# A change to a kernel

A Trainium2 kernel in raw Bass. Each change is traced through the code before it is run; then its result is given, and at the end why.

## The inputs

From the reference program:

~~~python
D_MODEL = 1024
BATCH = 1
SEQ = 256
DEPTH = 1
HEAD_DIM = 64
NSA_HEADS = 8
NSA_GROUPS = 2
NSA_REP = NSA_HEADS // NSA_GROUPS
CMP_BLOCK = 32
CMP_STRIDE = 16
CMP_HIDDEN = 256
SEL_BLOCK = 64
SEL_TOPK = 16
NSA_WINDOW = 512
NSA_QBLOCK = 128
SWA_HEADS = 8
SWA_KV_HEADS = 2
SWA_REP = SWA_HEADS // SWA_KV_HEADS
SWA_WINDOW = 128
SWA_QBLOCK = 128
D_FF = 4 * D_MODEL
NUM_BUCKETS = 32
MAX_DISTANCE = 1024
N_BIAS_HEADS = NSA_HEADS + SWA_HEADS
RMS_EPS = 1e-6
NSA_Q_DIM = NSA_HEADS * HEAD_DIM
NSA_KV_DIM = NSA_GROUPS * HEAD_DIM
SWA_Q_DIM = SWA_HEADS * HEAD_DIM
SWA_KV_DIM = SWA_KV_HEADS * HEAD_DIM
IN_SIZES = (NSA_Q_DIM,) + (NSA_KV_DIM,) * 6 + (3 * NSA_HEADS, SWA_Q_DIM, SWA_KV_DIM, SWA_KV_DIM, D_MODEL, D_MODEL)
IN_DIM = int(sum(IN_SIZES))
IN_OFFSETS = tuple(int(o) for o in np.cumsum(IN_SIZES)[:-1])
EPS = 1e-6
POOL_WINDOWS = (2, 4, 8, 16)
POOL_GROUPS = 4
POOL_WIDTH = D_MODEL // 2
POOL_GROUP_DIM = POOL_WIDTH // POOL_GROUPS
DN_HEADS = 8
CONV_WIDTH = 4
def setup_inputs(seed=0):
    out = dict(first_inputs(seed))
    for name, value in second_inputs(seed + 1).items():
        if name != "x":
            out[name + "_2"] = value
    return out
def setup_inputs(seed=0):
    import zlib
    import numpy as np
    out = dict(_drawn_inputs(seed))
    spreads = {}
    factors = {'attn_sinks': 6.288, 'dn_norm_w_2': 4.043, 'ffn_norm_w_2': 2.957}
    for name, (base, spread) in spreads.items():
        noise = np.random.default_rng([zlib.crc32(name.encode()), seed]).standard_normal(out[name].shape)
        drawn = base * np.exp(spread * noise) if base else spread * noise
        out[name] = jnp.asarray(drawn.astype(out[name].dtype))
    for name, factor in factors.items():
        out[name] = (out[name] * factor).astype(out[name].dtype)
    return out
~~~

## The kernel

This version passes the check below. Parts that the changes do not touch are left out, as marked.

~~~python
import math
import numpy as np
import concourse.bass as bass
from concourse import mybir
from concourse.alu_op_type import AluOpType as ALU
F32 = mybir.dt.float32
U32 = mybir.dt.uint32
ACT = mybir.ActivationFunctionType
AX = mybir.AxisListType.X
P = 128
SEQ = 256
TT = SEQ // P
D = 1024
KC = D // P
HEADS = 8
HD = 64
CMP_BLOCK, CMP_STRIDE = 32, 16
N_CMP = (SEQ - CMP_BLOCK) // CMP_STRIDE + 1
D_FF = 4 * D
EPS = 1e-6
MASKED = -1e30
BIAS_ROW = 384
POOL_WINDOWS = (2, 4, 8, 16)
CONV_TAPS = 4
CHUNK = 64
N_CHUNKS = SEQ // CHUNK
LEVELS = 6
UNITS = TT * HEADS
N_KEYS = 128
TOPK = 16
SLAB = 4096
RING = 3
GATHER = 8
_c = 0
CONST = {}
for _name, _n in (("ident", P), ("ones", P), ("tri", P), ("strict_neg", P), ("chunk_ones", P),
# ... lines 37 to 41 left out
N_CONST = _c
_c = 0
PARAM = {}
# ... lines 45 to 48 left out
    PARAM[_name] = (_c, _n)
    _c += _n
N_PARAM = _c
N_SLABS = 54
def t5_bucket_bounds():
    first = list(range(16))
    for b in range(16, 32):
        first.append(math.ceil(16 * 64 ** ((b - 16) / 16) - 1e-6))
    return first
def shape_constants():
    out = np.zeros((P, N_CONST), np.float32)
    def put(name, a):
        lo, n = CONST[name]
        out[:, lo:lo + n] = np.asarray(a, np.float32).reshape(-1, n)
    i, j = np.arange(P)[:, None], np.arange(P)[None, :]
    same = (i // CHUNK) == (j // CHUNK)
    put("ident", np.eye(P))
    put("ones", np.ones((P, P)))
    put("tri", same & (i <= j))
    put("strict_neg", -1.0 * (same & (i > j)))
    put("chunk_ones", same)
    put("levels", np.stack([(i >> (k + 1) == j >> (k + 1)) & ((i >> k) & 1 == 1) & ((j >> k) & 1 == 0)
                            for k in range(LEVELS)], 1).reshape(P, -1))
    n = np.arange(16)
    t = (np.arange(TT)[None, :, None] * P + np.arange(P)[:, None, None])
    seen = (n * CMP_STRIDE + CMP_BLOCK - 1 <= t) & (n < N_CMP)
    put("cmp_neg", np.where(seen, 0.0, MASKED).reshape(P, -1))
    put("cmp_keep", seen.reshape(P, -1))
    put("head_diag", (np.arange(P)[:, None] // 16) == np.arange(HEADS)[None, :])
    count = np.stack([1.0 / np.minimum(np.arange(1, 17), w) for w in POOL_WINDOWS])
    put("inv_count", np.broadcast_to(count.reshape(1, -1), (P, 4 * 16)))
    put("inv_window", np.broadcast_to(1.0 / np.array(POOL_WINDOWS), (P, 4)))
    put("eps", np.full((P, 1), EPS))
    put("eps_dk", np.full((P, 1), EPS * 128))
    put("neg_half", np.full((P, 16), -0.5))
    put("iota", np.broadcast_to(n, (P, 16)))
    hot = np.zeros((P, 2, BIAS_ROW), np.float32)
    dist = 255 - np.arange(BIAS_ROW)
    bucket = np.searchsorted(np.array(t5_bucket_bounds()), np.maximum(dist, 0), side="right") - 1
    for table, limit in enumerate((10 ** 6, 128)):
        ok = (dist >= 0) & (dist < limit)
        hot[bucket[ok], table, np.arange(BIAS_ROW)[ok]] = 1.0
        hot[32, table, ~ok] = 1.0
    put("buckets", hot)
    return out
def build(nc, x, consts, params, gains, weights, expert_down, expert_up, out):
    def sb(name, shape, dt=F32):
        return nc.alloc_sbuf_tensor(name, shape, dt)
    cst = sb("constants", [P, N_CONST])
    par = sb("parameters", [P, N_PARAM])
    ring = sb("weight_ring", [P, RING, SLAB])
    h_tok = sb("residual", [P, TT, D])
# ... lines 101 to 103 left out
    WORK = 30240
    work = sb("work", [P, WORK])
    small = sb("small", [P, 384])
    psum = nc.alloc_psum_tensor("psum", [P, 8, 512], F32)
    bias_dram = nc.dram_tensor("bias_rows_dram", [2, HEADS, P, BIAS_ROW], F32)
    def C(name):
        lo, n = CONST[name]
        return cst[:, lo:lo + n]
    def PR(name):
        lo, n = PARAM[name]
        return par[:, lo:lo + n]
    def view(tensor, lo, *dims):
        n = int(np.prod(dims))
        names = [f"d{i}" for i in range(len(dims))]
        v = tensor[:, lo:lo + n]
        if len(dims) == 1:
            return v
        return v.rearrange(f"p ({' '.join(names)}) -> p {' '.join(names)}",
                           **{a: s for a, s in zip(names[1:], dims[1:])})
    def bc(ap, shape, axis):
        return ap.unsqueeze(axis).to_broadcast(shape)
# ... lines 125 to 153 left out
    X = view(work, 0, UNITS, P)
    XT = view(work, 2048, UNITS, P)
# ... lines 156 to 180 left out
    xn = view(work, 0, TT, D)
    q_peer = view(work, 2048, 16, SEQ)
    key_scores = view(work, 6144, UNITS, 2, N_KEYS)
    up_tail = view(work, 10240, 4, D)
    y_acc = view(work, 14336, TT, D)
    dot_junk = view(work, 16384, D)
    normed3 = view(work, 17408, TT, D)
    routing = 19456
    left = view(work, routing, 2, N_KEYS)
    cand = view(work, routing + 256, 16, 16)
    cand_left = view(work, routing + 512, 256)
# ... lines 192 to 197 left out
    pos_i = view(work, routing + 1408, 2, 16).bitcast(U32)
    pos_f = view(work, routing + 1440, 2, 16)
    picked = view(work, routing + 1472, 2, 16)
    expert = view(work, routing + 1504, 2, 16).bitcast(U32)
    expert_later = view(work, routing + 1680, 2, 16).bitcast(U32)
    gate_e = view(work, routing + 1536, 3, 16)
    gate_s = view(work, routing + 1584, 3, 2)
    dots = view(work, routing + 1600, 2, 16)
    acts = view(work, routing + 1632, 2, 16)
    coef = view(work, routing + 1664, 2, 16)
    diags = view(work, routing + 1712, GATHER, P)
    ring_flat = ring[:, :, :].rearrange("p a b -> p (a b)")
    down_rows = view(ring_flat, 0, GATHER, D)
    def up_row(s):
        return ring_flat[:, (8 + s) * D:(9 + s) * D] if s < 4 else up_tail[:, s - 4, :]
    row_max = small[:, 0:8]
    neg_max = small[:, 8:16]
    denom = small[:, 16:24]
# ... lines 216 to 238 left out
    def S(name):
        if name not in sems:
            sems[name] = nc.alloc_semaphore(name)
        return sems[name]
    bank_full = [nc.alloc_semaphore(f"bank{b}_full") for b in range(8)]
    bank_free = [nc.alloc_semaphore(f"bank{b}_free") for b in range(8)]
    slab_in = [nc.alloc_semaphore(f"slab{r}_loaded") for r in range(RING)]
    down_in = [nc.alloc_semaphore(f"down_row{s}_loaded") for s in range(GATHER)]
    up_in = [nc.alloc_semaphore(f"up_row{s}_loaded") for s in range(GATHER)]
    filled = {}
    fills = [0] * 8
    slab_last = []
    def full(eng, name, bank=0):
        b, n = filled[name, bank]
        eng.wait_ge(bank_full[b], n)
        return psum[:, b, :]
    def freeing(eng):
        def free(ins, name, bank=0):
            b, n = filled[name, bank]
            ins.then_inc(bank_free[b], 1)
            eng.wait_ge(bank_free[b], n)
        return free
    signalled = {}
    def landed(eng, name):
        signalled[name] = signalled.get(name, 0) + 1
        eng.wait_ge(S(name), signalled[name])
    def drained(eng, name, bank=0):
        b, n = filled[name, bank]
        eng.wait_ge(bank_free[b], n)
    ATT = ((0, 1), (1, 1), (2, 1), (0, 0), (1, 0), (2, 0))
    def att_banks(t):
        return 4 if t else 2
    block = nc.Block()
    with block as block:
        @block.tensor
        def _(pe):
            next_bank = [0]
            slab_n = [0]
            def open_bank(name, i=0):
                b = next_bank[0]
                next_bank[0] = (b + 1) % 8
                if fills[b]:
                    pe.wait_ge(bank_free[b], fills[b])
                fills[b] += 1
                filled[name, i] = (b, fills[b])
                return psum[:, b, :]
            def close_bank(ins, name, i=0):
                ins.then_inc(bank_full[filled[name, i][0]], 1)
            def take_slab():
                n = slab_n[0]
                slab_n[0] += 1
                pe.wait_ge(slab_in[n % RING], 16 * (n // RING + 1))
                return ring[:, n % RING, :]
            def slab_read(name, i=0):
                slab_last.append(filled[name, i])
            def mm(o, l, r, start=True, stop=True):
                return nc.tensor.matmul(o, l, r, start=start, stop=stop)
            ident = C("ident")
            def transposes(name, src, n_banks=4):
                for i in range(n_banks):
                    ps = open_bank(name, i)
                    for a in range(2):
                        for t in range(TT):
                            c = 2 * i + a
                            ins = nc.tensor.transpose(ps[:, a * SEQ + t * P:a * SEQ + (t + 1) * P],
                                                      src[:, t, c * P:(c + 1) * P], ident)
                    close_bank(ins, name, i)
            def feature_major(name, moving, kcs, groups=4, last=True):
                w = take_slab().rearrange("p (k n) -> p k n", k=kcs)
                n_banks = (groups + 1) // 2
                for i in range(n_banks):
                    ps = open_bank(name, i)
                    for a in range(min(2, groups - 2 * i)):
                        f = (2 * i + a) * P
                        for k in range(kcs):
                            ins = mm(ps[:, a * SEQ:(a + 1) * SEQ], w[:, k, f:f + P], moving[:, k, :], k == 0, k == kcs - 1)
                    close_bank(ins, name, i)
                slab_read(name, n_banks - 1)
# ... lines 317 to 442 left out
            def up_proj(name, src, kcs):
                w = take_slab().rearrange("p (k n) -> p k n", k=kcs)
                for i in range(4):
                    ps = open_bank(name, i)
                    for a in range(2):
                        f = (2 * i + a) * P
                        for k in range(kcs):
                            ins = mm(ps[:, a * SEQ:(a + 1) * SEQ], w[:, k, f:f + P], src[:, k, :], k == 0, k == kcs - 1)
                    close_bank(ins, name, i)
                slab_read(name, 3)
# ... lines 453 to 499 left out
            def square_sums(s):
                pe.wait_ge(S("squares_ready"), s + 1)
                for i in range(2):
                    ps = open_bank(f"ssq{s}", i)
                    for a in range(2):
                        ins = mm(ps[:, a * SEQ:(a + 1) * SEQ], C("ones"), square_buf[:, s % 2, 2 * i + a, :])
                    close_bank(ins, f"ssq{s}", i)
# ... lines 507 to 653 left out
                drained(pe, "ffn_T", i)
            for s in range(4):
                feature_major(f"query{s}", uT, KC)
            keys = take_slab().rearrange("p (a n) -> p a n", n=N_KEYS)
            for s in range(4):
                for i in range(2):
                    drained(pe, f"query{s}", i)
            for t in range(TT):
                for i in range(4):
                    ps = open_bank(f"key_scores{t}", i)
                    for a in range(4):
                        hh = 4 * i + a
                        ins = mm(ps[:, a * P:(a + 1) * P], q_peer[:, hh, t * P:(t + 1) * P], keys[:, hh, :])
                    close_bank(ins, f"key_scores{t}", i)
            for t in range(TT):
                for i in range(4):
                    drained(pe, f"key_scores{t}", i)
            def up_step(n, par, first):
                if not first:
                    pe.wait_ge(S("y_added"), n - 1)
                for i in range(TOPK):
                    s = i % GATHER
                    pe.wait_ge(S("diag_ready"), n * TOPK + i + 1)
                    pe.wait_ge(up_in[s], n * 32 + (16 if i < GATHER else 32))
                    for half in range(2):
                        ins = mm(psum[:, 2 * par + half, :], diags[:, s, :], up_row(s)[:, half * 512:(half + 1) * 512],
                                 i == 0, i == TOPK - 1)
                    ins.then_inc(S("up_used"), 1)
            up_step(0, 0, True)
            up_step(1, 1, True)
            for m in range(1, 7):
                up_step(m * 2, 0, False)
                up_step(m * 2 + 1, 1, False)
            up_step(14, 0, False)
            up_step(15, 1, False)
        @block.vector
        def _(dve):
            free = freeing(dve)
            chained = [0]
            V = nc.vector
            def settle(ins):
                chained[0] += 1
                ins.then_inc(S("vector_chain"), 1)
                dve.wait_ge(S("vector_chain"), chained[0])
            def normalise(n, width, src, dst, gain=None):
                for t in range(TT):
                    last = V.tensor_tensor_reduce(out=sq_scratch(n), in0=src[:, t, :], in1=src[:, t, :], scale=1.0, scalar=0.0,
                                                  op0=ALU.mult, op1=ALU.add, accum_out=stat[:, 0, n, t:t + 1])
                    settle(last)
                V.tensor_scalar(stat[:, 1, n, 0:TT], stat[:, 0, n, 0:TT], 1.0 / width, EPS, ALU.mult, ALU.add)\
                    .then_inc(S("variance_ready"), 1)
                landed(dve, "variance_ready")
                dve.wait_ge(S("rstd_ready"), n + 1)
                for t in range(TT):
                    r = stat[:, 2, n, t:t + 1]
                    if gain is None:
                        last = V.tensor_scalar(dst[:, t, :], src[:, t, :], r, None, ALU.mult)
                    else:
                        last = V.scalar_tensor_tensor(out=dst[:, t, :], in0=src[:, t, :], scalar=r, in1=gain, op0=ALU.mult, op1=ALU.mult)
                return last
            def sq_scratch(n):
                return dot_junk if n >= 6 else (work[:, 28256:29280] if n == 4 else sq_junk)
            def drain_T(name, gain):
                g = PR(gain)
                for i in range(4):
                    ps = full(dve, name, i)
                    free(V.tensor_tensor(uT[:, 2 * i:2 * i + 2, :], ps.rearrange("p (a n) -> p a n", a=2),
                                         bc(g[:, 2 * i:2 * i + 2], [P, 2, SEQ], 2), ALU.mult), name, i)
# ... lines 722 to 895 left out
            def l2_scale(s):
                for i in range(2):
                    drained(dve, f"ssq{s}", i)
                settle(V.reciprocal(norm_buf, norm_buf))
                V.tensor_tensor(post[:, 4 * s:4 * s + 4, :], post[:, 4 * s:4 * s + 4, :], norm_buf, ALU.mult)\
                    .then_inc(S("normalised_ready"), 1)
                landed(dve, "normalised_ready")
# ... lines 903 to 984 left out
                V.tensor_tensor(XT[:, u, :], level_L[:, G % 2, :, :], bc(C("ident"), [P, 4, P], 1), ALU.add)
                ps = full(dve, "level0", G).rearrange("p (a n) -> p a n", a=4)
                free(V.tensor_tensor(X[:, u, :], ps, bc(C("ident"), [P, 4, P], 1), ALU.add), "level0", G)
# ... lines 988 to 1062 left out
                    free(V.tensor_tensor(hcol, ps, hcol, ALU.add), "mix_out", i)
                    drained(dve, "mix_out", i)
            dve.wait_ge(S("gains_loaded"), 32)
            normalise(6, D, h_tok, xn, gain_bc[:, 0, :]).then_inc(S("normed_ready"), 1)
            landed(dve, "normed_ready")
            def route(n, par, chain):
                for half in range(2):
                    values = key_scores_of(n, half)
                    chain(V.max(top_v[:, half, 0:8], values))
                    chain(V.match_replace(left[:, half, :], top_v[:, half, 0:8], values, -3e38))
                    chain(V.max(top_v[:, half, 8:16], left[:, half, :]))
                    V.max_index(top_i[:, half, 0:8], top_v[:, half, 0:8], values)
                    chain(V.max_index(top_i[:, half, 8:16], top_v[:, half, 8:16], left[:, half, :]))
                V.tensor_copy(top_f, top_i)
                chain(V.tensor_tensor(cand, bc(top_v[:, 0, :], [P, 16, 16], 2), bc(top_v[:, 1, :], [P, 16, 16], 1), ALU.add))
                cf = cand.rearrange("p a b -> p (a b)")
                chain(V.max(best_v[:, 0:8], cf))
                chain(V.match_replace(cand_left, best_v[:, 0:8], cf, -3e38))
                chain(V.max(best_v[:, 8:16], cand_left))
                V.max_index(best_pos[:, 0:8], best_v[:, 0:8], cf)
                chain(V.max_index(best_pos[:, 8:16], best_v[:, 8:16], cand_left))
                V.tensor_scalar(gate_e[:, par, :], best_v, best_v[:, 0:1], None, ALU.subtract)
                V.tensor_scalar(pos_i[:, 0, :], best_pos, 4, None, ALU.logical_shift_right)
                chain(V.tensor_scalar(pos_i[:, 1, :], best_pos, 15, None, ALU.bitwise_and))
                chain(V.tensor_copy(pos_f, pos_i))
                for half in range(2):
                    last = V.tensor_tensor(hot[:, half, :, :], bc(pos_f[:, half, :], [P, 16, 16], 2), bc(C("iota"), [P, 16, 16], 1), ALU.is_equal)
                chain(last)
                for half in range(2):
                    last = V.tensor_tensor(hot[:, half, :, :], hot[:, half, :, :], bc(top_f[:, half, :], [P, 16, 16], 1), ALU.mult)
                chain(last)
                chain(V.reduce_sum(picked, hot, AX))
                return V.scalar_tensor_tensor(out=expert[:, par, :], in0=picked[:, 0, :], scalar=float(N_KEYS), in1=picked[:, 1, :],
                                              op0=ALU.mult, op1=ALU.add)
            ks_flat = work[:, 6144:6144 + UNITS * 2 * N_KEYS]
            def key_scores_of(n, half):
                if isinstance(n, int):
                    return key_scores[:, n, half, :]
                return ks_flat[:, bass.ds(n * (2 * N_KEYS) + half * N_KEYS, N_KEYS)]
            def tile_rows(flat, t, lo, size):
                if isinstance(t, int):
                    return flat[:, t * D + lo:t * D + lo + size]
                return flat[:, bass.ds(t * D + lo, size)]
            xn_flat = work[:, 0:TT * D]
            y_flat = work[:, 14336:14336 + TT * D]
            for t in range(TT):
                for i in range(4):
                    drained(dve, f"key_scores{t}", i)
            settle(V.memset(y_flat, 0.0))
            class Chain:
                def __init__(self, sem, base):
                    self.sem, self.base, self.n = sem, base, 0
                def __call__(self, ins):
                    self.n += 1
                    ins.then_inc(self.sem, 1)
                    dve.wait_ge(self.sem, self.base + self.n)
            ROUTE_CHAIN = 18
            def do_route(n, par):
                chain = Chain(S("route_chain"), n * ROUTE_CHAIN)
                route(n, par, chain).then_inc(S("routed"), 1)
                landed(dve, "routed")
                assert chain.n == ROUTE_CHAIN, chain.n
            def do_dots(n, par, t):
                for i in range(TOPK):
                    s = i % GATHER
                    dve.wait_ge(down_in[s], n * 32 + (16 if i < GATHER else 32))
                    if i >= 1:
                        dve.wait_ge(S("dots_done"), n * TOPK + i)
                    V.tensor_tensor_reduce(out=dot_junk, in0=tile_rows(xn_flat, t, 0, D), in1=down_rows[:, s, :], scale=1.0, scalar=0.0,
                                           op0=ALU.mult, op1=ALU.add, accum_out=dots[:, par, i:i + 1]).then_inc(S("dots_done"), 1)
                    landed(dve, "dots_done")
            def do_coefs(n, par):
                chain = Chain(S("coef_chain"), n * 2)
                dve.wait_ge(S("gate_exp_ready"), n + 1)
                chain(V.reciprocal(gate_s[:, par, 1:2], gate_s[:, par, 0:1]))
                dve.wait_ge(S("gelu_ready"), n + 1)
                chain(V.tensor_scalar(acts[:, par, :], acts[:, par, :], gate_s[:, par, 1:2], None, ALU.mult))
                V.tensor_copy(expert_later[:, par, :], expert[:, par, :])
                V.tensor_tensor(coef[:, par, :], acts[:, par, :], gate_e[:, par, :], ALU.mult).then_inc(S("coef_ready"), 1)
                landed(dve, "coef_ready")
            def do_y(n, par, t):
                dve.wait_ge(S("up_used"), (n + 1) * TOPK)
                for half in range(2):
                    y = tile_rows(y_flat, t, half * 512, 512)
                    last = V.tensor_tensor(y, psum[:, 2 * par + half, :], y, ALU.add)
                last.then_inc(S("y_added"), 1)
                landed(dve, "y_added")
            do_route(0, 0)
            do_route(1, 1)
            do_dots(0, 0, 0)
            do_coefs(0, 0)
            def step(n, par, t_next, t_prev, first=False, routes=True, more=True):
                if routes:
                    do_route(n + 2, par)
                if not first:
                    do_y(n - 1, 1 - par, t_prev)
                if more:
                    do_dots(n + 1, 1 - par, t_next)
                    do_coefs(n + 1, 1 - par)
            step(0, 0, 0, 0, first=True)
            step(1, 1, 0, 0)
            for m in range(1, 7):
                step(m * 2, 0, m // 4, (m - 1) // 4)
                step(m * 2 + 1, 1, (m + 1) // 4, m // 4)
            step(14, 0, 1, 1, routes=False)
            step(15, 1, 1, 1, routes=False, more=False)
            do_y(15, 1, 1)
            dve.wait_ge(S("y_added"), UNITS)
            for t in range(TT):
                last = V.tensor_tensor(h_tok[:, t, :], h_tok[:, t, :], y_acc[:, t, :], ALU.add)
            settle(last)
            normalise(7, D, h_tok, normed3, gain_bc[:, 1, :]).then_inc(S("result_ready"), 1)
            landed(dve, "result_ready")
        @block.scalar
        def _(act):
            free = freeing(act)
            A = nc.scalar
            def copy(out_, in_, scale=1.0):
                return A.activation(out_, in_, ACT.Copy, scale=scale)
            act.dma_start(cst[:, :], consts).then_inc(S("constants_loaded"), 16)
            act.dma_start(par[:, :], params).then_inc(S("parameters_loaded"), 16)
            for table in range(2):
                if table:
# ... lines 1186 to 1220 left out
            def att_probs_T(n):
                for b in range(att_banks(ATT[n][1])):
                    ps = full(act, f"probs_T{n}", b)
                    free(copy(probs_T[:, b * 512:(b + 1) * 512], ps), f"probs_T{n}", b)
            def drain_gate(name, dst, s, func=ACT.Sigmoid):
                for i in range(2):
                    ps = full(act, name, i)
                    free(A.activation(dst[:, 4 * s + 2 * i:4 * s + 2 * i + 2, :].rearrange("p a n -> p (a n)"), ps, func), name, i)
# ... lines 1229 to 1283 left out
            def drain_qkv(s):
                for i in range(2):
                    ps = full(act, f"qkv{s}", i)
                    c = 4 * s + 2 * i
                    free(copy(pre[:, c:c + 2, 3:3 + SEQ], ps.rearrange("p (a n) -> p a n", a=2)), f"qkv{s}", i)
            def silu(s):
                act.wait_ge(S("conv_ready"), s + 1)
                a = post[:, 4 * s:4 * s + 4, :].rearrange("p a n -> p (a n)")
                A.activation(a, a, ACT.Silu).then_inc(S("silu_ready"), 1)
                landed(act, "silu_ready")
            def norms(s):
                if s:
                    act.wait_ge(S("normalised_ready"), s)
                for i in range(2):
                    ps = full(act, f"ssq{s}", i)
                    q = s >= 2
                    free(A.activation(norm_buf[:, 2 * i:2 * i + 2, :].rearrange("p a n -> p (a n)"), ps, ACT.Sqrt,
                                      bias=C("eps_dk") if q else C("eps"), scale=128.0 if q else 1.0), f"ssq{s}", i)
# ... lines 1302 to 1376 left out
            for i in range(4):
                ps = full(act, "ffn_T", i)
                free(copy(uT[:, 2 * i:2 * i + 2, :].rearrange("p a n -> p (a n)"), ps), "ffn_T", i)
            for s in range(4):
                for i in range(2):
                    ps = full(act, f"query{s}", i)
                    free(copy(q_peer[:, 4 * s + 2 * i:4 * s + 2 * i + 2, :].rearrange("p a n -> p (a n)"), ps), f"query{s}", i)
            for t in range(TT):
                for i in range(4):
                    ps = full(act, f"key_scores{t}", i)
                    a = key_scores[:, t * HEADS + 2 * i:t * HEADS + 2 * i + 2, :, :].rearrange("p u a n -> p (u a n)")
                    free(copy(a, ps), f"key_scores{t}", i)
            def gate_exp(n, par):
                act.wait_ge(S("routed"), n + 1)
                A.activation(gate_e[:, par, :], gate_e[:, par, :], ACT.Exp, accum_out=gate_s[:, par, 0:1]).then_inc(S("gate_exp_ready"), 1)
                landed(act, "gate_exp_ready")
            def gelu(n, par):
                act.wait_ge(S("dots_done"), (n + 1) * TOPK)
                A.activation(acts[:, par, :], dots[:, par, :], ACT.Gelu).then_inc(S("gelu_ready"), 1)
                landed(act, "gelu_ready")
            def diagonals(n, par, first=False):
                act.wait_ge(S("coef_ready"), n + 1)
                for i in range(TOPK):
                    if not first or i >= GATHER:
                        act.wait_ge(S("up_used"), n * TOPK + i - GATHER + 1)
                    A.activation(diags[:, i % GATHER, :], C("ident"), ACT.Copy, scale=coef[:, par, i:i + 1]).then_inc(S("diag_ready"), 1)
                    landed(act, "diag_ready")
            def step(n, par, first=False, routes=True, more=True):
                if routes:
                    gate_exp(n + 2, par)
                diagonals(n, par, first)
                if more:
                    gelu(n + 1, 1 - par)
            gate_exp(0, 0)
            gate_exp(1, 1)
            gelu(0, 0)
            step(0, 0, first=True)
            step(1, 1)
            for m in range(1, 7):
                step(m * 2, 0)
                step(m * 2 + 1, 1)
            step(14, 0, routes=False)
            step(15, 1, routes=False, more=False)
        @block.gpsimd
        def _(pool):
            free = freeing(pool)
            G_ = nc.gpsimd
            def rstd(n, width=TT):
                pool.wait_ge(S("variance_ready"), n + 1)
                G_.tensor_tensor(stat[:, 2, n, 0:width], stat[:, 1, n, 0:width], C("neg_half")[:, 0:width], ALU.pow)\
                    .then_inc(S("rstd_ready"), 1)
                landed(pool, "rstd_ready")
            pool.wait_ge(S("constants_loaded"), 16)
            for n in range(5):
                rstd(n)
            for s in range(4):
                pool.wait_ge(S("silu_ready"), s + 1)
                if s >= 2:
                    full(pool, f"ssq{s - 2}", 1)
# ... lines 1436 to 1464 left out
            rstd(6)
            def gather(table, dst, index, sem):
                G_.indirect_dma_start(out=dst, out_offset=None, in_=table,
                                      in_offset=bass.IndirectOffsetOnAxis(ap=index, axis=0)).then_inc(sem, 16)
            def down(n, par, i, first=False):
                if i == 0:
                    pool.wait_ge(S("routed"), n + 1)
                if not first or i >= GATHER:
                    pool.wait_ge(S("dots_done"), n * TOPK + i - GATHER + 1)
                gather(expert_down, down_rows[:, i % GATHER, :], expert[:, par, i:i + 1], down_in[i % GATHER])
            def up(n, par, i, first=False):
                if i == 0:
                    pool.wait_ge(S("coef_ready"), n + 1)
                if not first or i >= GATHER:
                    pool.wait_ge(S("up_used"), n * TOPK + i - GATHER + 1)
                gather(expert_up, up_row(i % GATHER), expert_later[:, par, i:i + 1], up_in[i % GATHER])
            def step(n, par, first=False, more=True):
                for i in range(TOPK):
                    up(n, par, i, first)
                    if more:
                        down(n + 1, 1 - par, i)
            for i in range(TOPK):
                down(0, 0, i, first=True)
            step(0, 0, first=True)
            step(1, 1)
            for m in range(1, 7):
                step(m * 2, 0)
                step(m * 2 + 1, 1)
            step(14, 0)
            step(15, 1, more=False)
            rstd(7)
        @block.sync
        def _(sp):
            sp.dma_start(h_tok[:, :, :], x.rearrange("(t p) d -> p t d", p=P)).then_inc(S("x_loaded"), 16)
            for n in range(N_SLABS):
                if n >= RING:
                    b, v = slab_last[n - RING]
                    if b == "mlp":
                        sp.wait_ge(S("mlp_out_slab_read"), v)
                    else:
                        sp.wait_ge(bank_full[b], v)
                sp.dma_start(ring[:, n % RING, :], weights[n]).then_inc(slab_in[n % RING], 16)
                if n == 3:
                    sp.dma_start(gain_bc[:, :, :], gains[0:2].unsqueeze(0).to_broadcast([P, 2, D])).then_inc(S("gains_loaded"), 16)
                if n == 40:
                    sp.wait_ge(S("residual_updated"), 2)
                    sp.dma_start(gain_bc[:, :, :], gains[2:4].unsqueeze(0).to_broadcast([P, 2, D])).then_inc(S("gains_loaded"), 16)
            sp.wait_ge(S("result_ready"), 1)
            sp.dma_start(out.rearrange("(t p) d -> p t d", p=P), normed3).then_inc(S("result_stored"), 16)
            sp.wait_ge(S("result_stored"), 16)
def lay_out(a):
    w1 = a["w_in"][0]
    w2 = a["w_in_2"][0]
    def slab(w, k=KC):
        w = np.pad(w, ((0, 0), (0, SLAB // k - w.shape[1])))
        return w.reshape(k, P, -1).transpose(1, 0, 2).reshape(P, -1)
# ... lines 1521 to 1524 left out
    slabs = [
        slab(paired(0)),
        slab(np.concatenate([at(768, 128), at(1024, 128), at(1816, 128)], 1)),
        slab(np.concatenate([at(896, 128), at(1152, 128), at(1944, 128), at(1280, 24)], 1)),
        slab(paired(1304)),
        slab(at(2072, 512)), slab(at(2584, 512)),
# ... lines 1531 to 1539 left out
    cols = [k0, k0 + 512, q0, q0 + 512, v0, v0 + 512, 0, z0, z0 + 512, ga0, ga0 + 512, gb0, gb0 + 512]
# ... lines 1541 to 1544 left out
    slabs += [slab(a["peer_w_query_2"][0][:, s * 512:(s + 1) * 512]) for s in range(4)]
    keys = np.stack([a["peer_keys_1_2"][0], a["peer_keys_2_2"][0]], 1)
    keys = keys.reshape(16, N_KEYS, P).transpose(2, 0, 1).reshape(P, -1)
    slabs.append(np.pad(keys, ((0, 0), (0, SLAB - keys.shape[1]))))
    assert len(slabs) == N_SLABS
    par = np.zeros((P, N_PARAM), np.float32)
    def put(name, v):
        lo, n = PARAM[name]
        v = np.asarray(v)
        par[:v.shape[0], lo:lo + n] = v.reshape(v.shape[0], n)
# ... lines 1555 to 1572 left out
    put("pool_w", a["pool_w_2"][0].transpose(1, 0, 2))
    gains = np.stack([a["norm_mix_post"][0], a["norm_mlp_post"][0], a["ffn_norm_w_2"][0], a["final_norm_w_2"]])
    return {
        "x": a["x"][0], "constants": shape_constants(), "parameters": par, "gains": gains, "weights": np.stack(slabs),
        "expert_down": a["peer_down_2"][0], "expert_up": a["peer_up_2"][0],
    }
def kernel(**inputs):
    import concourse.bacc as bacc
    from concourse.bass_utils import run_bass_kernel_spmd
    arrays = {k: np.ascontiguousarray(v) for k, v in lay_out({k: np.asarray(v) for k, v in inputs.items()}).items()}
    nc = bacc.Bacc("TRN2", target_bir_lowering=False, num_devices=1)
    args = [nc.dram_tensor(f"{name}_dram", v.shape, mybir.dt.from_np(v.dtype), kind="ExternalInput").ap()
            for name, v in arrays.items()]
    out = nc.dram_tensor("out_dram", (SEQ, D), F32, kind="ExternalOutput").ap()
    build(nc, *args, out)
    r = run_bass_kernel_spmd(nc, [{f"{name}_dram": v for name, v in arrays.items()}], core_ids=[0])
    return r.results[0]["out_dram"].reshape(1, SEQ, D)
~~~

## The check

Each version is built for the chip and then run in the instruction-level simulator with its race detector on. The run must end, and the outputs must be finite and agree with the reference within bounds. A version can fail by a data race, a semaphore race, a deadlock, NaN or inf, wrong values, a read of memory that it has not written, or a refusal by the build. The simulator fills memory that was never written with NaN and refuses most reads of bytes that still belong to an earlier tile.

## Change 1, to the kernel above

~~~diff
--- before.py
+++ after.py
@@ -30,7 +30,9 @@
 TOPK = 16
 SLAB = 4096
 RING = 3
-GATHER = 8
+DOWN_ROWS = 8
+UP_ROWS = 4
+DIAGS = 8
 _c = 0
 CONST = {}
 for _name, _n in (("ident", P), ("ones", P), ("tri", P), ("strict_neg", P), ("chunk_ones", P),
@@ -49,7 +51,7 @@
     PARAM[_name] = (_c, _n)
     _c += _n
 N_PARAM = _c
-N_SLABS = 54
+N_SLABS = 53
 def t5_bucket_bounds():
     first = list(range(16))
     for b in range(16, 32):
@@ -91,7 +93,7 @@
         hot[32, table, ~ok] = 1.0
     put("buckets", hot)
     return out
-def build(nc, x, consts, params, gains, weights, expert_down, expert_up, out):
+def build(nc, x, consts, params, gains, weights, keys_in, expert_down, expert_up, out):
     def sb(name, shape, dt=F32):
         return nc.alloc_sbuf_tensor(name, shape, dt)
     cst = sb("constants", [P, N_CONST])
@@ -181,11 +183,12 @@
     xn = view(work, 0, TT, D)
     q_peer = view(work, 2048, 16, SEQ)
     key_scores = view(work, 6144, UNITS, 2, N_KEYS)
-    up_tail = view(work, 10240, 4, D)
-    y_acc = view(work, 14336, TT, D)
+    up_rows = view(work, 10240, UP_ROWS, D)
+    keys = view(work, 14336, 16, N_KEYS)
     dot_junk = view(work, 16384, D)
-    normed3 = view(work, 17408, TT, D)
-    routing = 19456
+    normed3 = view(work, 2048, TT, D)
+    routing = 17408
+    down_rows = view(work, 20480, DOWN_ROWS, D)
     left = view(work, routing, 2, N_KEYS)
     cand = view(work, routing + 256, 16, 16)
     cand_left = view(work, routing + 512, 256)
@@ -198,18 +201,13 @@
     pos_i = view(work, routing + 1408, 2, 16).bitcast(U32)
     pos_f = view(work, routing + 1440, 2, 16)
     picked = view(work, routing + 1472, 2, 16)
-    expert = view(work, routing + 1504, 2, 16).bitcast(U32)
-    expert_later = view(work, routing + 1680, 2, 16).bitcast(U32)
+    expert = view(work, routing + 1744, 4, 16).bitcast(U32)
     gate_e = view(work, routing + 1536, 3, 16)
     gate_s = view(work, routing + 1584, 3, 2)
     dots = view(work, routing + 1600, 2, 16)
     acts = view(work, routing + 1632, 2, 16)
     coef = view(work, routing + 1664, 2, 16)
-    diags = view(work, routing + 1712, GATHER, P)
-    ring_flat = ring[:, :, :].rearrange("p a b -> p (a b)")
-    down_rows = view(ring_flat, 0, GATHER, D)
-    def up_row(s):
-        return ring_flat[:, (8 + s) * D:(9 + s) * D] if s < 4 else up_tail[:, s - 4, :]
+    diags = view(work, routing + 1824, DIAGS, P)
     row_max = small[:, 0:8]
     neg_max = small[:, 8:16]
     denom = small[:, 16:24]
@@ -243,8 +241,8 @@
     bank_full = [nc.alloc_semaphore(f"bank{b}_full") for b in range(8)]
     bank_free = [nc.alloc_semaphore(f"bank{b}_free") for b in range(8)]
     slab_in = [nc.alloc_semaphore(f"slab{r}_loaded") for r in range(RING)]
-    down_in = [nc.alloc_semaphore(f"down_row{s}_loaded") for s in range(GATHER)]
-    up_in = [nc.alloc_semaphore(f"up_row{s}_loaded") for s in range(GATHER)]
+    down_in = [nc.alloc_semaphore(f"down_row{s}_loaded") for s in range(DOWN_ROWS)]
+    up_in = [nc.alloc_semaphore(f"up_row{s}_loaded") for s in range(UP_ROWS)]
     filled = {}
     fills = [0] * 8
     slab_last = []
@@ -654,38 +652,30 @@
                 drained(pe, "ffn_T", i)
             for s in range(4):
                 feature_major(f"query{s}", uT, KC)
-            keys = take_slab().rearrange("p (a n) -> p a n", n=N_KEYS)
-            for s in range(4):
+                if s == 0:
+                    pe.wait_ge(S("keys_loaded"), 16)
                 for i in range(2):
                     drained(pe, f"query{s}", i)
+                for t in range(TT):
+                    ps = open_bank(f"key_scores{s}", t)
+                    for a in range(4):
+                        hh = 4 * s + a
+                        ins = mm(ps[:, a * P:(a + 1) * P], q_peer[:, hh, t * P:(t + 1) * P], keys[:, hh, :])
+                    close_bank(ins, f"key_scores{s}", t)
             for t in range(TT):
-                for i in range(4):
-                    ps = open_bank(f"key_scores{t}", i)
-                    for a in range(4):
-                        hh = 4 * i + a
-                        ins = mm(ps[:, a * P:(a + 1) * P], q_peer[:, hh, t * P:(t + 1) * P], keys[:, hh, :])
-                    close_bank(ins, f"key_scores{t}", i)
-            for t in range(TT):
-                for i in range(4):
-                    drained(pe, f"key_scores{t}", i)
-            def up_step(n, par, first):
-                if not first:
-                    pe.wait_ge(S("y_added"), n - 1)
+                for half in range(2):
+                    open_bank("y", 2 * t + half)
+            def up_step(n, t, first=False, last=False):
                 for i in range(TOPK):
-                    s = i % GATHER
+                    s = i % UP_ROWS
                     pe.wait_ge(S("diag_ready"), n * TOPK + i + 1)
-                    pe.wait_ge(up_in[s], n * 32 + (16 if i < GATHER else 32))
+                    pe.wait_ge(up_in[s], 16 * ((n * TOPK + i) // UP_ROWS + 1))
                     for half in range(2):
-                        ins = mm(psum[:, 2 * par + half, :], diags[:, s, :], up_row(s)[:, half * 512:(half + 1) * 512],
-                                 i == 0, i == TOPK - 1)
+                        ins = mm(psum[:, filled["y", 2 * t + half][0], :], diags[:, i % DIAGS, :], up_rows[:, s, half * 512:(half + 1) * 512],
+                                 first and i == 0, last and i == TOPK - 1)
                     ins.then_inc(S("up_used"), 1)
-            up_step(0, 0, True)
-            up_step(1, 1, True)
-            for m in range(1, 7):
-                up_step(m * 2, 0, False)
-                up_step(m * 2 + 1, 1, False)
-            up_step(14, 0, False)
-            up_step(15, 1, False)
+            for n in range(UNITS):
+                up_step(n, n % 2, first=n < TT, last=n >= UNITS - TT)
         @block.vector
         def _(dve):
             free = freeing(dve)
@@ -1067,7 +1057,7 @@
             landed(dve, "normed_ready")
             def route(n, par, chain):
                 for half in range(2):
-                    values = key_scores_of(n, half)
+                    values = key_scores[:, n, half, :]
                     chain(V.max(top_v[:, half, 0:8], values))
                     chain(V.match_replace(left[:, half, :], top_v[:, half, 0:8], values, -3e38))
                     chain(V.max(top_v[:, half, 8:16], left[:, half, :]))
@@ -1092,23 +1082,8 @@
                     last = V.tensor_tensor(hot[:, half, :, :], hot[:, half, :, :], bc(top_f[:, half, :], [P, 16, 16], 1), ALU.mult)
                 chain(last)
                 chain(V.reduce_sum(picked, hot, AX))
-                return V.scalar_tensor_tensor(out=expert[:, par, :], in0=picked[:, 0, :], scalar=float(N_KEYS), in1=picked[:, 1, :],
+                return V.scalar_tensor_tensor(out=expert[:, n % 4, :], in0=picked[:, 0, :], scalar=float(N_KEYS), in1=picked[:, 1, :],
                                               op0=ALU.mult, op1=ALU.add)
-            ks_flat = work[:, 6144:6144 + UNITS * 2 * N_KEYS]
-            def key_scores_of(n, half):
-                if isinstance(n, int):
-                    return key_scores[:, n, half, :]
-                return ks_flat[:, bass.ds(n * (2 * N_KEYS) + half * N_KEYS, N_KEYS)]
-            def tile_rows(flat, t, lo, size):
-                if isinstance(t, int):
-                    return flat[:, t * D + lo:t * D + lo + size]
-                return flat[:, bass.ds(t * D + lo, size)]
-            xn_flat = work[:, 0:TT * D]
-            y_flat = work[:, 14336:14336 + TT * D]
-            for t in range(TT):
-                for i in range(4):
-                    drained(dve, f"key_scores{t}", i)
-            settle(V.memset(y_flat, 0.0))
             class Chain:
                 def __init__(self, sem, base):
                     self.sem, self.base, self.n = sem, base, 0
@@ -1119,16 +1094,17 @@
             ROUTE_CHAIN = 18
             def do_route(n, par):
                 chain = Chain(S("route_chain"), n * ROUTE_CHAIN)
+                drained(dve, f"key_scores{n // 4}", n % 2)
                 route(n, par, chain).then_inc(S("routed"), 1)
                 landed(dve, "routed")
                 assert chain.n == ROUTE_CHAIN, chain.n
             def do_dots(n, par, t):
                 for i in range(TOPK):
-                    s = i % GATHER
-                    dve.wait_ge(down_in[s], n * 32 + (16 if i < GATHER else 32))
+                    s = i % DOWN_ROWS
+                    dve.wait_ge(down_in[s], 16 * ((n * TOPK + i) // DOWN_ROWS + 1))
                     if i >= 1:
                         dve.wait_ge(S("dots_done"), n * TOPK + i)
-                    V.tensor_tensor_reduce(out=dot_junk, in0=tile_rows(xn_flat, t, 0, D), in1=down_rows[:, s, :], scale=1.0, scalar=0.0,
+                    V.tensor_tensor_reduce(out=dot_junk, in0=xn[:, t, :], in1=down_rows[:, s, :], scale=1.0, scalar=0.0,
                                            op0=ALU.mult, op1=ALU.add, accum_out=dots[:, par, i:i + 1]).then_inc(S("dots_done"), 1)
                     landed(dve, "dots_done")
             def do_coefs(n, par):
@@ -1137,39 +1113,25 @@
                 chain(V.reciprocal(gate_s[:, par, 1:2], gate_s[:, par, 0:1]))
                 dve.wait_ge(S("gelu_ready"), n + 1)
                 chain(V.tensor_scalar(acts[:, par, :], acts[:, par, :], gate_s[:, par, 1:2], None, ALU.mult))
-                V.tensor_copy(expert_later[:, par, :], expert[:, par, :])
+                if n >= 2:
+                    dve.wait_ge(S("diag_ready"), (n - 1) * TOPK)
                 V.tensor_tensor(coef[:, par, :], acts[:, par, :], gate_e[:, par, :], ALU.mult).then_inc(S("coef_ready"), 1)
                 landed(dve, "coef_ready")
-            def do_y(n, par, t):
-                dve.wait_ge(S("up_used"), (n + 1) * TOPK)
-                for half in range(2):
-                    y = tile_rows(y_flat, t, half * 512, 512)
-                    last = V.tensor_tensor(y, psum[:, 2 * par + half, :], y, ALU.add)
-                last.then_inc(S("y_added"), 1)
-                landed(dve, "y_added")
             do_route(0, 0)
             do_route(1, 1)
             do_dots(0, 0, 0)
             do_coefs(0, 0)
-            def step(n, par, t_next, t_prev, first=False, routes=True, more=True):
-                if routes:
-                    do_route(n + 2, par)
-                if not first:
-                    do_y(n - 1, 1 - par, t_prev)
-                if more:
-                    do_dots(n + 1, 1 - par, t_next)
-                    do_coefs(n + 1, 1 - par)
-            step(0, 0, 0, 0, first=True)
-            step(1, 1, 0, 0)
-            for m in range(1, 7):
-                step(m * 2, 0, m // 4, (m - 1) // 4)
-                step(m * 2 + 1, 1, (m + 1) // 4, m // 4)
-            step(14, 0, 1, 1, routes=False)
-            step(15, 1, 1, 1, routes=False, more=False)
-            do_y(15, 1, 1)
-            dve.wait_ge(S("y_added"), UNITS)
+            for n in range(UNITS):
+                if n + 2 < UNITS:
+                    do_route(n + 2, n % 2)
+                if n + 1 < UNITS:
+                    do_dots(n + 1, (n + 1) % 2, (n + 1) % 2)
+                    do_coefs(n + 1, (n + 1) % 2)
+            dve.wait_ge(S("up_used"), UNITS * TOPK)
             for t in range(TT):
-                last = V.tensor_tensor(h_tok[:, t, :], h_tok[:, t, :], y_acc[:, t, :], ALU.add)
+                for half in range(2):
+                    cols = slice(half * 512, (half + 1) * 512)
+                    last = V.tensor_tensor(h_tok[:, t, cols], psum[:, filled["y", 2 * t + half][0], :], h_tok[:, t, cols], ALU.add)
             settle(last)
             normalise(7, D, h_tok, normed3, gain_bc[:, 1, :]).then_inc(S("result_ready"), 1)
             landed(dve, "result_ready")
@@ -1377,15 +1339,14 @@
             for i in range(4):
                 ps = full(act, "ffn_T", i)
                 free(copy(uT[:, 2 * i:2 * i + 2, :].rearrange("p a n -> p (a n)"), ps), "ffn_T", i)
-            for s in range(4):
+            scores_by_head = key_scores.rearrange("p (h t) a n -> p h t (a n)", t=TT)
+            def drain_query(s):
                 for i in range(2):
                     ps = full(act, f"query{s}", i)
                     free(copy(q_peer[:, 4 * s + 2 * i:4 * s + 2 * i + 2, :].rearrange("p a n -> p (a n)"), ps), f"query{s}", i)
-            for t in range(TT):
-                for i in range(4):
-                    ps = full(act, f"key_scores{t}", i)
-                    a = key_scores[:, t * HEADS + 2 * i:t * HEADS + 2 * i + 2, :, :].rearrange("p u a n -> p (u a n)")
-                    free(copy(a, ps), f"key_scores{t}", i)
+                for t in range(TT):
+                    ps = full(act, f"key_scores{s}", t)
+                    free(copy(scores_by_head[:, 2 * s:2 * s + 2, t, :], ps.rearrange("p (h n) -> p h n", h=2)), f"key_scores{s}", t)
             def gate_exp(n, par):
                 act.wait_ge(S("routed"), n + 1)
                 A.activation(gate_e[:, par, :], gate_e[:, par, :], ACT.Exp, accum_out=gate_s[:, par, 0:1]).then_inc(S("gate_exp_ready"), 1)
@@ -1397,26 +1358,23 @@
             def diagonals(n, par, first=False):
                 act.wait_ge(S("coef_ready"), n + 1)
                 for i in range(TOPK):
-                    if not first or i >= GATHER:
-                        act.wait_ge(S("up_used"), n * TOPK + i - GATHER + 1)
-                    A.activation(diags[:, i % GATHER, :], C("ident"), ACT.Copy, scale=coef[:, par, i:i + 1]).then_inc(S("diag_ready"), 1)
+                    if not first or i >= DIAGS:
+                        act.wait_ge(S("up_used"), n * TOPK + i - DIAGS + 1)
+                    A.activation(diags[:, i % DIAGS, :], C("ident"), ACT.Copy, scale=coef[:, par, i:i + 1]).then_inc(S("diag_ready"), 1)
                     landed(act, "diag_ready")
-            def step(n, par, first=False, routes=True, more=True):
-                if routes:
-                    gate_exp(n + 2, par)
-                diagonals(n, par, first)
-                if more:
-                    gelu(n + 1, 1 - par)
+            drain_query(0)
+            drain_query(1)
             gate_exp(0, 0)
             gate_exp(1, 1)
+            drain_query(2)
             gelu(0, 0)
-            step(0, 0, first=True)
-            step(1, 1)
-            for m in range(1, 7):
-                step(m * 2, 0)
-                step(m * 2 + 1, 1)
-            step(14, 0, routes=False)
-            step(15, 1, routes=False, more=False)
+            drain_query(3)
+            for n in range(UNITS):
+                if n + 2 < UNITS:
+                    gate_exp(n + 2, n % 2)
+                diagonals(n, n % 2, n == 0)
+                if n + 1 < UNITS:
+                    gelu(n + 1, (n + 1) % 2)
         @block.gpsimd
         def _(pool):
             free = freeing(pool)
@@ -1466,37 +1424,32 @@
             def gather(table, dst, index, sem):
                 G_.indirect_dma_start(out=dst, out_offset=None, in_=table,
                                       in_offset=bass.IndirectOffsetOnAxis(ap=index, axis=0)).then_inc(sem, 16)
-            def down(n, par, i, first=False):
+            def down(n, i):
                 if i == 0:
                     pool.wait_ge(S("routed"), n + 1)
-                if not first or i >= GATHER:
-                    pool.wait_ge(S("dots_done"), n * TOPK + i - GATHER + 1)
-                gather(expert_down, down_rows[:, i % GATHER, :], expert[:, par, i:i + 1], down_in[i % GATHER])
-            def up(n, par, i, first=False):
-                if i == 0:
-                    pool.wait_ge(S("coef_ready"), n + 1)
-                if not first or i >= GATHER:
-                    pool.wait_ge(S("up_used"), n * TOPK + i - GATHER + 1)
-                gather(expert_up, up_row(i % GATHER), expert_later[:, par, i:i + 1], up_in[i % GATHER])
-            def step(n, par, first=False, more=True):
+                if n or i >= DOWN_ROWS:
+                    pool.wait_ge(S("dots_done"), n * TOPK + i - DOWN_ROWS + 1)
+                gather(expert_down, down_rows[:, i % DOWN_ROWS, :], expert[:, n % 4, i:i + 1], down_in[i % DOWN_ROWS])
+            def up(n, i):
+                if n or i >= UP_ROWS:
+                    pool.wait_ge(S("up_used"), n * TOPK + i - UP_ROWS + 1)
+                gather(expert_up, up_rows[:, i % UP_ROWS, :], expert[:, n % 4, i:i + 1], up_in[i % UP_ROWS])
+            for i in range(TOPK):
+                down(0, i)
+            for n in range(UNITS):
                 for i in range(TOPK):
-                    up(n, par, i, first)
-                    if more:
-                        down(n + 1, 1 - par, i)
-            for i in range(TOPK):
-                down(0, 0, i, first=True)
-            step(0, 0, first=True)
-            step(1, 1)
-            for m in range(1, 7):
-                step(m * 2, 0)
-                step(m * 2 + 1, 1)
-            step(14, 0)
-            step(15, 1, more=False)
+                    up(n, i)
+                    if n + 1 < UNITS:
+                        down(n + 1, i)
             rstd(7)
         @block.sync
         def _(sp):
             sp.dma_start(h_tok[:, :, :], x.rearrange("(t p) d -> p t d", p=P)).then_inc(S("x_loaded"), 16)
             for n in range(N_SLABS):
+                if n == N_SLABS - 2:
+                    b, v = filled["mix_out", 3]
+                    sp.wait_ge(bank_full[b], v)
+                    sp.dma_start(keys, keys_in.rearrange("p (a n) -> p a n", n=N_KEYS)).then_inc(S("keys_loaded"), 16)
                 if n >= RING:
                     b, v = slab_last[n - RING]
                     if b == "mlp":
@@ -1545,7 +1498,6 @@
     slabs += [slab(a["peer_w_query_2"][0][:, s * 512:(s + 1) * 512]) for s in range(4)]
     keys = np.stack([a["peer_keys_1_2"][0], a["peer_keys_2_2"][0]], 1)
     keys = keys.reshape(16, N_KEYS, P).transpose(2, 0, 1).reshape(P, -1)
-    slabs.append(np.pad(keys, ((0, 0), (0, SLAB - keys.shape[1]))))
     assert len(slabs) == N_SLABS
     par = np.zeros((P, N_PARAM), np.float32)
     def put(name, v):
@@ -1573,7 +1525,7 @@
     put("pool_w", a["pool_w_2"][0].transpose(1, 0, 2))
     gains = np.stack([a["norm_mix_post"][0], a["norm_mlp_post"][0], a["ffn_norm_w_2"][0], a["final_norm_w_2"]])
     return {
-        "x": a["x"][0], "constants": shape_constants(), "parameters": par, "gains": gains, "weights": np.stack(slabs),
+        "x": a["x"][0], "constants": shape_constants(), "parameters": par, "gains": gains, "weights": np.stack(slabs), "keys": keys,
         "expert_down": a["peer_down_2"][0], "expert_up": a["peer_up_2"][0],
     }
 def kernel(**inputs):
~~~

### Trace

1. Hunks in order.
 - Constants: `GATHER` splits into `DOWN_ROWS` 8, `UP_ROWS` 4, `DIAGS` 8; `N_SLABS` becomes 53; `build` gains `keys_in`.
 - Map of `work`: `up_rows` 10240, `keys` 14336, `normed3` 2048, `routing` 17408, `down_rows` 20480; `expert` has 4 slots, `expert_later` is gone.
 - Semaphores: `up_in` has 4 entries; `keys_loaded` is new; `y_added` is gone.
 - Tensor: each query slab is followed by its key scores; four "y" banks stay open over all 16 units.
 - Vector: unit n is now head n//2, tile n%2; `do_y` and the memset are gone; `do_coefs` gains a `diag_ready` wait.
 - Scalar: `drain_query` is interleaved with `gate_exp` and `gelu`.
 - Pool: `up` loses its `coef_ready` wait.
 - Sync: a keys DMA before slab 51. Host: the keys slab becomes the "keys" input.

2. Space in `work`, in words. `keys` is 14336 to 16384, `dot_junk` 16384 to 17408. In routing, `expert` is +1744 to +1808 and `diags` +1824 to +2848, ending at 20256, below 20480. `down_rows` ends at 28672, below 30240. `coef` ends at +1696. No two printed views live at the same time overlap: `normed3` lies on `q_peer`, taken in step 9. Views between `routing + 512` and `+1408` are partly left out but move with `routing`.

3. Slabs and keys DMA. Queries are slabs 49 to 52, so the sync wait at n = 51 stands after slabs 49 and 50 are issued. Can `bank_full` of ("mix_out", 3) depend on slab 51? The mixing output precedes the queries, so no. Slab 52 waits for `slab_last[49]`, query0, which the tensor engine closes before `pe.wait_ge(S("keys_loaded"), 16)`. No cycle. `keys_loaded` has one increment of 16, so the wait is exact.
 The DMA overwrites 14336 to 16384. The printed later writers there are none; the earlier layout is left out, and so is token_major_out. The wait shows the tensor engine finished its mixing output, hence everything that fed it. What follows on Vector is residual, norm and `dot_junk`, all outside these words.
 Host order is x, constants, parameters, gains, weights, keys, expert_down, expert_up, matching the signature.

4. Key score layout. Bank ("key_scores s", t) holds hh = 4s..4s+3, that is heads 2s and 2s+1 with two halves each. The copy writes `scores_by_head[:, 2 * s:2 * s + 2, t, :]`, units 4s+t and 4s+2+t. For s = 2, t = 1 these are units 9 and 11. `do_route(11)` waits on `key_scores{11 // 4}` = key_scores2, index 1: the right bank. ScalarE copies from PSUM into SBUF in fp32, which is legal. Could Vector read unit 0 while unit 1 is being written? Yes, but the words are disjoint.

5. Banks. Each s takes four banks (two query, two scores), so s = 0 and s = 2 share four, s = 1 and s = 3 the others, and "y" takes those of s = 2. `open_bank` waits for `bank_free` of them. ACT drains s = 3 from the other four. Units with t = 0 write "y" 0 and 1, t = 1 write 2 and 3; start is set at n = 0 and n = 1 with i = 0, stop at n = 14 and 15. The Trainium skill (PSUM page) warns that two open groups in one bank × quadrant lose sums by `first_mm`; here each bank carries one group. Vector reads after `up_used` 256, with one PSUM input and one SBUF input, when no matmul is left.

6. Start-up cycle check. ACT: drain_query(0), drain_query(1), gate_exp(0), gate_exp(1), drain_query(2), gelu(0), drain_query(3). Does anything ahead of gelu(0) need a later ACT item? Routes 0 and 1 need key_scores0 only. do_dots(0) needs `down(0, i)`, which needs `routed` 1 and earlier dots. gelu(0) needs `dots_done` 16. coefs(0) needs gelu(0), which needs query2, whose slab is free to arrive. Tensor query3 reuses the banks of s = 1, already drained. No cycle.

7. Steady state. Vector at n: route(n+2), dots(n+1), coefs(n+1). ACT: gate_exp(n+2), diagonals(n), gelu(n+1). Pool: up(n,i), down(n+1,i).
 For n = 0: `up(0,4)` wants `up_used` 1, hence diagonal 0, hence coefs(0), done. `down(1,8)` wants `dots_done` 17, met by `down(1,0)`. For n = 7, `up(7,15)` wants `up_used` 124, needing diagonals of unit 7 after `gate_exp(9)`; route(9) precedes dots(8) on Vector, so it is issued. At n = 15 neither down nor gelu is asked for. The new wait in coefs(n) is `diag_ready` (n-1)*16, i.e. diagonals(n-2), ahead of gelu(n) on ACT. The loop keeps moving.

8. Row semaphores, with g = 16n+i. `up` waits for `up_used` g-3, so use g-4 is done and had waited `up_in`; only one transfer per slot semaphore is in flight, and the wait 16*(g//4+1) names it. First trip g = 0: 16; g = 4: 32; g = 255: 16*64. `down` waits `dots_done` g-7, with slot 8 likewise. Diagonals wait `up_used` g-7. All exact.

9. Reuse of small buffers.
 - `up(n)` without `coef_ready`: does Pool know the indices are ready? `down(n,0)` waited `routed` n+1 earlier in the same queue.
 - Slot n%4 is rewritten by route(n+4). Did every up(n) gather end? `up(n+1,3)` waits `up_used` 16(n+1), which follows PE's last `up_in` wait of unit n; `down(n+2,3)` is issued later, and Vector waited for it in dots(n+2), before route(n+4). Ordered.
 - `coef`: diagonals(n-2) are covered by the new wait. `acts`, `dots` and `gate_e` are reused only after coefs(n) landed on Vector.
 - `normed3` over `q_peer`: Vector waited for key_scores3 drains in routes 12 and 13, hence the matmuls reading `q_peer` are finished.
 - `down_rows` in `work`: the gathers start after `routed` 1, after the mixing output.

10. Overlap newly created: routing now runs during queries 2 and 3, which read `uT`. Its allocation is left out. If it lay in `work`, the gap above 28672 would hold 1568 words and `uT` needs 2048; no printed view places it there. The verdict does not rest on it.

11. Removed waits: the loop over all key score drains is replaced per unit; `y_added` goes with its buffer. The residual sum uses `last` for four instructions and settles on the final one; ScalarE/VectorE queues are strict FIFO, and the ones before it write other columns of `h_tok`. Nothing rewrites the "y" banks.

12. No printed line yields a fault. The riskiest access is the rewriting of an `expert` slot under an up gather, closed by `pool.wait_ge(S("up_used"), n * TOPK + i - UP_ROWS + 1)` together with the `down_in` wait in `do_dots`. Second is the keys DMA into `work`, closed by the wait on ("mix_out", 3). The forecast is a pass, with residual doubt about the unprinted earlier layout.

Verdict before the run: it passes the check (chance of passing: 84 in 100).

### Result

The version passed the check.

## Why change 1 passed

A near version failed with a data race:

~~~text
RaceCondition: Single-core race (core 0)
WRITE(weight_ring) without proper synchronization with prior op WRITE(weight_ring) that updates slab0_loaded to 288, but this WRITE only waited on slab0_loaded >= 272. Both are SDMA packets (numbered per (queue, engine) ring, over the whole run, in the order their producers registered them): prior is packets on HWDGE queue of SP (qSPDynamicHW) engines 0,1,2,3,4,5,6,7,8,9,10,11,12,13,14,15 (#55 on engine 0); current is packets on SWDGE queue 0 (qPoolDynamic) engines 0,1,2,3,4,5,6,7,8,9,10,11,12,13,14,15 (#0 on engine 0): different DMA queues, and nothing but a waited semaphore orders packets ac [cut]
[cut]
~~~

From that version to this one (the hunks that bear on the fault; 6 others are left out):

~~~diff
--- before.py
+++ after.py
@@ -182,9 +184,10 @@
     q_peer = view(work, 2048, 16, SEQ)
     key_scores = view(work, 6144, UNITS, 2, N_KEYS)
-    up_tail = view(work, 10240, 4, D)
+    up_rows = view(work, 10240, UP_ROWS, D)
     keys = view(work, 14336, 16, N_KEYS)
     dot_junk = view(work, 16384, D)
-    normed3 = view(work, 17408, TT, D)
-    routing = 19456
+    normed3 = view(work, 2048, TT, D)
+    routing = 17408
+    down_rows = view(work, 20480, DOWN_ROWS, D)
     left = view(work, routing, 2, N_KEYS)
     cand = view(work, routing + 256, 16, 16)
@@ -205,9 +208,5 @@
     acts = view(work, routing + 1632, 2, 16)
     coef = view(work, routing + 1664, 2, 16)
-    diags = view(work, routing + 1824, GATHER, P)
-    ring_flat = ring[:, :, :].rearrange("p a b -> p (a b)")
-    down_rows = view(ring_flat, 0, GATHER, D)
-    def up_row(s):
-        return ring_flat[:, (8 + s) * D:(9 + s) * D] if s < 4 else up_tail[:, s - 4, :]
+    diags = view(work, routing + 1824, DIAGS, P)
     row_max = small[:, 0:8]
     neg_max = small[:, 8:16]
~~~

The change starts routing early: `drained(dve, f"key_scores{n // 4}", n % 2)` lets unit 0 route once the first scores are copied, while query slabs 51 and 52 may still be loading. With the waits of this version, a gather's destination must therefore not be the ring. What keeps it right is `down_rows = view(work, 20480, DOWN_ROWS, D)` with `up_rows = view(work, 10240, UP_ROWS, D)`.

The near version kept `down_rows = view(ring_flat, 0, GATHER, D)`, 8192 words, which are ring slots 0 and 1. The message reports a write of `weight_ring` by packet #0 of the Pool queue against an SP write that takes `slab0_loaded` to 288. That is 16 × 18, slab 51, the query2 slab. The gather's chain only reached 272, slab 48. The first down gather is the likely current write. The message gives the rule: only a waited semaphore orders packets of different queues.

The original kernel also gathered into the ring. It was protected there because Vector ran `drained(dve, f"key_scores{t}", i)` for all eight banks before any route, and the scores come after every slab has been taken.

On a chip. No chip run of this version is shown, and a pass in the simulator leaves that open.

The trace in hindsight. The forecast was right. Step 9 comes nearest to the deciding point: "the gathers start after `routed` 1, after the mixing output". It checks the new home of `down_rows` against earlier users of `work`, but no step says that slabs 51 and 52 can still be landing then, or that leaving the ring removes that conflict. Step 12 instead ranks the `expert` slot as riskiest; its two waits do close that. Steps 3 and 10 rest on left-out lines (the earlier layout of `work`, the place of `uT`); the pass settles both for the simulator only. The counts of steps 7 and 8 (124, 17, 16 × 64) recount correctly.

To carry over. When a change lets a consumer start before the last loads of a ring have been taken, check every buffer that aliases the ring: work out which load of each slot the consumer's waits actually cover, and compare it with the slot's last load.
